# A change to a kernel

A Trainium2 kernel in raw Bass. Each change is traced through the code before it is run; then its result is given, and at the end why.

## The inputs

From the reference program:

~~~python
D_MODEL = 2048
BATCH = 1
SEQ = 256
DEPTH = 2
CHUNK = 64
N_MIXERS = 2
Q_BLOCK = 128
MLA_HEADS = 16
QK_NOPE = 128
QK_ROPE = 64
V_HEAD = 128
Q_LORA = 512
KV_LORA = 512
ROPE_THETA = 10000.0
MLA_QK = QK_NOPE + QK_ROPE
MLA_WIDTH = MLA_HEADS * V_HEAD
MLA_IN = Q_LORA + KV_LORA + QK_ROPE + MLA_WIDTH
ML_HEADS = 8
ML_QK = 128
ML_V = 256
ML_QK_WIDTH = ML_HEADS * ML_QK
ML_WIDTH = ML_HEADS * ML_V
CONV_W = 4
ML_IN = 2 * ML_QK_WIDTH + 2 * ML_WIDTH + 2 * ML_HEADS + ML_WIDTH
ALPHA = (2 * DEPTH) ** 0.25
BETA = (8 * DEPTH) ** -0.25
EPS = 1e-6
DEPTH_2 = 1
HEAD_DIM = 64
N_MIXERS_2 = 4
GROUP_WIDTH = D_MODEL // N_MIXERS_2
N_HEADS = GROUP_WIDTH // HEAD_DIM
NSA_KV_HEADS = 2
NSA_GQA = N_HEADS // NSA_KV_HEADS
CMP_LEN = 32
CMP_STRIDE = 16
SLC_LEN = 64
SLC_TOP = 16
WINDOW = 512
FORCE_BONUS = 1.0e3
N_BUCKETS = 32
MAX_DISTANCE = 1024
CONV_W_2 = 3
CHUNK_2 = 128
D_FF = -(-8 * D_MODEL // (3 * 256)) * 256
NEG_INF = -1.0e30
A_Q_COLS = N_HEADS * HEAD_DIM
def setup_inputs(seed=0):
    out = dict(first_inputs(seed))
    for name, value in second_inputs(seed + 1).items():
        if name != "x":
            out[name + "_2"] = value
    return out
def setup_inputs(seed=0):
    import zlib
    import numpy as np
    out = dict(_drawn_inputs(seed))
    spreads = {}
    factors = {'mla_q_norm': 8.0,
     'mla_kv_norm': 8.0,
     'ml_conv_b': 8.0,
     'ml_head_norm': 8.0,
     'q_gain_2': 4.564,
     'k_gain_2': 6.325}
    for name, (base, spread) in spreads.items():
        noise = np.random.default_rng([zlib.crc32(name.encode()), seed]).standard_normal(out[name].shape)
        drawn = base * np.exp(spread * noise) if base else spread * noise
        out[name] = __import__('jax').numpy.asarray(drawn.astype(out[name].dtype))
    for name, factor in factors.items():
        out[name] = (out[name] * factor).astype(out[name].dtype)
    return out
~~~

## The kernel

This version passes the check below. Parts that the changes do not touch are left out, as marked.

~~~python
from contextlib import ExitStack
import numpy as np
import concourse.bass as bass
from concourse import mybir
F32 = mybir.dt.float32
I32 = mybir.dt.int32
FR = mybir.dt.float32r
ALU = mybir.AluOpType
ACT = mybir.ActivationFunctionType
AX = mybir.AxisListType.X
T = 256
DM = 2048
# ... lines 13 to 20 left out
KO = 4
# ... lines 22 to 26 left out
    def t_blocks(src, blocks, rows, ko=0, row0=0):
# ... lines 28 to 66 left out
    for half in range(2):
# ... lines 68 to 77 left out
def pack_tiles(tiles):
    places, kinds, c = [], [tiles[0][3]], 0
    for t in tiles:
        w = tile_width(t)
        if c + w > HCOLS or t[3] != kinds[-1]:
            kinds.append(t[3])
            c = 0
        places.append((len(kinds) - 1, c))
        c += w
    if len(kinds) % 2:
        kinds.append("none")
# ... lines 89 to 94 left out
PCOL = {}
_n = 0
for _name, _w in [("q_norm", 4), ("kv_norm", 4), ("ln_w", 32), ("ln_b", 32), ("conv_w", 64), ("conv_b", 16),
                  ("head_norm", 16), ("norm_mix", 16), ("norm_ffn", 16), ("q_gain", 1), ("k_gain", 1),
                  ("cmp_pos", 64), ("conv2", 12), ("group_gain", 16), ("ib", 1), ("fb", 1), ("table", 8)]:
    PCOL[_name] = (_n, _w)
    _n += _w
NP = _n
CCOL = {}
_n = 0
for _name, _w in [("ident", 128), ("bones", 128), ("U", 128), ("mC", 256), ("mS", 384), ("tril", 128),
                  ("R12", 256), ("u", 128), ("v", 128), ("invf", 1), ("rowv", 1), ("ones", 128), ("J", 128),
# ... lines 107 to 115 left out
def constants():
# ... lines 117 to 127 left out
    put("mS", np.concatenate([strict, np.ones((128, 128)), strict], 1))
# ... lines 129 to 145 left out
    put("ones", np.ones((128, 128)))
# ... lines 147 to 149 left out
class Queue:
    def __init__(self, eng, sem):
        self.eng, self.sem, self.n, self.seen = eng, sem, 0, {}
    def wait(self, *toks):
        for t in toks:
            if t is None:
                continue
            if isinstance(t, list):
                self.wait(*t)
                continue
            s, v = t
            if self.seen.get(id(s), 0) < v:
                self.eng.wait_ge(s, v)
                self.seen[id(s)] = v
    def mark(self, ins):
        ins.then_inc(self.sem, 1)
        self.n += 1
# ... lines 167 to 172 stand in the diff
            return ctx.enter_context(nc.semaphore(name))
        top = [nc.sbuf_base + 31 & ~31]
        def sb(name, cols, dt=F32, at=None):
            if at is None:
                at = top[0]
                top[0] += -(-4 * cols // 32) * 32
            return nc.alloc_sbuf_tensor_at(name, [128, cols], dt, offset=at)
        pv = sb("pv", NP)
        cst = sb("cst", NC_)
        small = sb("small", 64)
        mu_acc = sb("mu_acc", 2 * T)
        mu, acc = mu_acc[:, 0:T], mu_acc[:, T:2 * T]
        X = sb("X", 4096)
        xh0 = top[0]
        XH = sb("XH", 4096, FR)
        xl0 = top[0]
        XL = sb("XL", 4096, FR)
# ... lines 190 to 195 left out
        AR = sb("AR", 21504, at=a0_)
        def ar(o, n):
            return AR[:, o:o + n]
        def ar_r(name, o, n):
            return sb(name, n, FR, at=a0_ + 4 * o)
        bank = [ctx.enter_context(nc.psum_tensor(f"bank{i}", [128, 512], F32)) for i in range(8)]
        PE = Queue(nc.tensor, sem("s_pe"))
        DV = Queue(nc.vector, sem("s_dve"))
        AC = Queue(nc.scalar, sem("s_act"))
# ... lines 205 to 207 left out
        s_cst, s_pv, s_pos, s_rv, s_bt, s_E, s_oh, s_sgu, s_out, s_fin = (
            sem(n) for n in ("s_cst", "s_pv", "s_pos", "s_rv", "s_bt", "s_E", "s_oh", "s_sgu", "s_out", "s_fin"))
        vec = {"ts": nc.vector.tensor_scalar, "tt": nc.vector.tensor_tensor,
               "stt": nc.vector.scalar_tensor_tensor, "copy": nc.vector.tensor_copy,
               "red": nc.vector.tensor_reduce, "recip": nc.vector.reciprocal,
               "memset": nc.vector.memset, "scan": nc.vector.tensor_tensor_scan,
               "bns": nc.vector.bn_stats, "bna": nc.vector.bn_aggr}
        def V_(name, *a, w=(), **k):
            DV.wait(*w)
            return DV.mark(vec[name](*a, **k))
        def V(name, *a, w=(), **k):
            DV.wait(DV.last())
            return V_(name, *a, w=w, **k)
        def A_(out_, in_, func, w=(), **k):
            AC.wait(*w)
            return AC.mark(nc.scalar.activation(out_, in_, func, **k))
        def A(out_, in_, func, w=(), **k):
            AC.wait(AC.last())
            return A_(out_, in_, func, w=w, **k)
        def mm(o, lhsT, rhs, start, stop):
            return nc.tensor.matmul(o, lhsT, rhs, start=start, stop=stop)
        def P(name, rows=128):
            o, w = PCOL[name]
            return pv[0:rows, o:o + w]
# ... lines 232 to 234 left out
        def blk(t, i, n=1):
            return t[:, i * T:(i + n) * T]
        def prev(d, i):
            return d[i] if i >= 0 else None
        def pipe(n, stages, filler=None, pieces=0, at=(0,)):
            slots, k, done = (n + len(stages) - 1) * len(at), 0, 0
            for step in range(n + len(stages) - 1):
                for s in range(len(stages) - 1, -1, -1):
                    if s in at:
                        k += 1
                        go(filler, pieces * k // slots - done)
# ... lines 246 to 248 left out
        def then(*gens):
            for g in gens:
                yield from g
        def go(gen, n=None):
            while gen is not None and (n is None or n > 0):
                if next(gen, "end") == "end":
                    return
                n = None if n is None else n - 1
# ... lines 257 to 316 left out
        def used(ins):
# ... lines 318 to 321 left out
            t = PE.mark(ins)
# ... lines 323 to 328 left out
        free = {i: None for i in range(8)}
        BIG = [0, 1, 2]
        turn = [0]
        def next_bank():
            b = BIG[turn[0] % len(BIG)]
            turn[0] += 1
            PE.wait(free[b])
            return b
# ... lines 337 to 342 left out
        def proj(n_blocks, xh, xl, nk, evac, ko=0, rdy=None, pre=None):
            last = {}
            kb = [0, 1, 2, 3]
            at = {}
            for n, k in tile_order(n_blocks, nk, ko):
                if k == 0:
                    if n < ko:
                        at[n] = kb[n]
                        PE.wait(free[kb[n]])
                    else:
                        at[n] = next_bank()
                if rdy is not None:
                    PE.wait(rdy[k])
                wt = take()
                ins = mul(bank[at[n]][:, 0:T], wt, blk(xh, k), blk(xl, k), k == 0, k == nk - 1)
                t = used(ins)
                if k == nk - 1:
                    last[n] = t or PE.mark(ins)
                    if n == ko - 1 and pre is not None:
                        pre()
                    if n >= ko:
                        free[at[n]] = evac(n, bank[at[n]][:, 0:T], last[n])
                    elif n == ko - 1:
                        for m in range(ko):
                            free[at[m]] = evac(m, bank[at[m]][:, 0:T], last[m])
                if k % 4 == 3:
                    yield
        def proj_tm(n_blocks, xh, xl, nk, width, evac, every=4):
            for n in range(n_blocks):
                bs = [next_bank(), next_bank()]
                for k in range(nk):
                    wh, wl = take()
                    for tb in range(2):
                        o = bank[bs[tb]][:, 0:width]
                        s = slice(k * T + tb * 128, k * T + (tb + 1) * 128)
                        mm(o, xh[:, s], wh, k == 0, False)
                        mm(o, xh[:, s], wl, False, False)
                        ins = mm(o, xl[:, s], wh, False, k == nk - 1)
                    t = used(ins)
                    if k % every == every - 1 and k < nk - 1:
                        yield
                tk = t or PE.mark(ins)
                for tb in range(2):
                    free[bs[tb]] = evac(n, tb, bank[bs[tb]], tk)
                yield
        ones = C("ones")
        ident = C("ident")
        def total(src, w, n=1, b=4):
            PE.wait(free[b], *w)
            for k in range(n):
                ins = mm(bank[b][:, 0:T], ones, src[:, k * T:(k + 1) * T], k == 0, k == n - 1)
            return PE.mark(ins)
        def rstd(dst, src, n, eps_col, w=()):
            o = CCOL["eps"][0] + eps_col
            rows = dst.shape[0]
            A(dst, src, ACT.Ln, scale=1.0 / n, bias=cst[0:rows, o:o + 1], w=w)
            return A(dst, dst, ACT.Exp, scale=-0.5)
        def halves(src, hi, lo, w=(), scale=None):
            if scale is None:
                t = A_(hi, src, ACT.Copy, w=w)
# ... lines 403 to 408 stand in the diff
                nc.scalar.wait_ge(DV.sem, DV.n)
                nc.scalar.wait_ge(AC.sem, AC.n)
                nc.scalar.dma_start(dumps[name], ap).then_inc(s_out, 16)
                dump_n[0] += 1
                nc.scalar.wait_ge(s_out, 16 * dump_n[0])
                t = AC.mark(nc.scalar.activation(small[:, 63:64], cst[:, 0:1], ACT.Copy))
                DV.wait(t)
                PE.wait(t)
        for q in range(4):
            nc.sync.dma_start(X[:, q * 1024:(q + 1) * 1024], dr["x"][:, q * 1024:(q + 1) * 1024]).then_inc(s_x[q], 16)
# ... lines 419 to 424 left out
        nc.scalar.dma_start(pv[:, :], dr["pv"][:, :]).then_inc(s_pv, 16)
        nc.scalar.dma_start(cst[:, :], dr["cst"][:, :]).then_inc(s_cst, 16)
        t_cst, t_pv = (s_cst, 16), (s_pv, 16)
        rdy = {}
        for q in range(4):
            s = slice(q * 1024, (q + 1) * 1024)
            t = halves(X[:, s], XH[:, s], XL[:, s], w=[(s_x[q], 16)])
            if q == 0:
                pump()
            for k in range(4 * q, 4 * q + 4):
                rdy[k] = t
        Vt, Z = ar(0, 4096), ar(4096, 4096)
        CH, CL, KH, KL = (ar_r(n, 8192 + 1024 * i, 1024) for i, n in enumerate(("CH", "CL", "KH", "KL")))
        qr = [ar(12288, 1024), ar(13312, 1024)]
        krm = ar(14336, 2048)
        cos, sin = ar(16384, 256), ar(16640, 256)
        Pm = [ar(16896 + 384 * i, 384) for i in range(2)]
        PT = [ar(17664 + 384 * i, 384) for i in range(2)]
        gt = [ar(18432 + 256 * i, 256) for i in range(2)]
        rt = [ar(18944 + 256 * i, 256) for i in range(2)]
        posf, ang, tmp = ar(19712, 256), ar(19968, 256), ar(20224, 256)
        rsx, rsy = ar(20480, 256), ar(20736, 256)
        ko_ = ar(20992, 512)
        qn = sb("QN", 4096, at=xh0)
        kn = sb("KN", 4096, at=xl0)
        cq, ckv, sqc, krT, kr12 = ar(0, 1024), ar(1024, 1024), ar(2048, 1024), AR[0:64, 3072:3328], ar(3328, 512)
        def ev_c(n, ps, tk):
# ... lines 452 to 460 stand in the diff
        V("copy", posf, posi[:, :], w=[(s_pos, 16)])
        o = CCOL["invf"][0]
        V("ts", ang, posf, cst[:, o:o + 1], None, ALU.mult)
        two_pi = 2 * np.pi
        p1 = float(np.float32(6.28125))
        p2 = float((np.float32(two_pi - 6.28125).view(np.uint32) & np.uint32(0xFFFFF000)).view(np.float32))
        p3 = float(np.float32(two_pi - p1 - p2))
        magic = 12582912.0
        V("ts", tmp, ang, float(1.0 / two_pi), magic, ALU.mult, ALU.add)
        V("ts", tmp, tmp, magic, None, ALU.subtract)
        for p in (p1, p2, p3):
            V("stt", ang, tmp, -p, ang, ALU.mult, ALU.add)
        V("ts", tmp, ang, 3.1415925, -3.1415925, ALU.min, ALU.max)
        t_sin = A_(sin, tmp, ACT.Sin, w=[DV.last()])
        V("stt", ang, ang, -1.0, ang, ALU.mult, ALU.min)
# ... lines 476 to 508 stand in the diff
        t_grp = {}
        def mla_groups():
            for g in range(4):
                yield from proj(2, CH, CL, 4, lambda n, ps, tk: A_(qr[n][:, g * T:(g + 1) * T], ps, ACT.Copy, w=[tk]))
                x1, x2 = (qr[n][:, g * T:(g + 1) * T] for n in range(2))
                V("tt", rt[0], x2, sin, ALU.mult, w=[AC.last()])
                V_("tt", rt[1], x1, sin, ALU.mult)
                V("tt", x1, x1, cos, ALU.mult)
                V("tt", x1, x1, rt[0], ALU.subtract)
                V("tt", x2, x2, cos, ALU.mult)
                V("tt", x2, x2, rt[1], ALU.add)
                yield from proj(4, CH, CL, 4, lambda n, ps, tk: A_(blk(qn, 4 * g + n), ps, ACT.Copy, w=[tk]))
                yield from proj(4, KH, KL, 4, lambda n, ps, tk: V_("copy", blk(kn, 4 * g + n), ps, w=[tk]))
                yield from proj_tm(1, KH, KL, 4, 512, lambda n, tb, ps, tk:
                                   A_(Vt[:, tb * 2048 + g * 512:tb * 2048 + (g + 1) * 512], ps[:, :], ACT.Copy,
                                      w=[tk]))
                t_grp[g] = [AC.last(), DV.last()]
        DV.wait(PE.last(), t_z)
        AC.wait(PE.last(), DV.last())
        PE.wait(t_cn)
        gen = mla_groups()
        while 0 not in t_grp:
            go(gen, 1)
# ... lines 532 to 534 left out
        tk_s, tk_e, tk_r, tk_t, tk_c, tk_o, tk_n, tk_h, tk_g, rdy = ({} for _ in range(10))
        def st_scores(h):
            while h // 4 not in t_grp:
                go(gen, 1)
# ... lines 539 to 542 left out
            k = [blk(kn, h), blk(krm, 2 * i), blk(krm, 2 * i + 1)]
# ... lines 544 to 548 left out
            tk_s[h] = PE.mark(mm(S[:, 256:384], C("u", 1), C("v", 1), False, True))
        def st_max(h):
            S, m = bank[3 + h % 2], mx[h % 2]
            V_("red", m[:, 0:1], S[:, 0:128], AX, ALU.max, w=[tk_s[h], prev(tk_e, h - 2)])
            V_("red", m[:, 1:2], S[:, 128:384], AX, ALU.max)
            tk_n[h] = V("ts", m, m, -sc, None, ALU.mult)
        def st_exp(h):
            S, m = bank[3 + h % 2], mx[h % 2]
            A_(Pm[h % 2][:, 0:128], S[:, 0:128], ACT.Exp, scale=sc, bias=m[:, 0:1], accum_out=ss[h % 2][:, 0:1],
               w=[tk_n[h], prev(tk_t, h - 2), prev(tk_r, h - 2)])
            tk_e[h] = A_(Pm[h % 2][:, 128:384], S[:, 128:384], ACT.Exp, scale=sc, bias=m[:, 1:2],
# ... lines 560 to 566 left out
        def st_turn(h):
            b, p = bank[5 + h % 2], Pm[h % 2]
            PE.wait(free[5 + h % 2], tk_r[h])
            for j in range(3):
                ins = nc.tensor.transpose(b[:, 128 * j:128 * j + 128], p[:, 128 * j:128 * j + 128], ident)
            tk_t[h] = PE.mark(ins)
        def st_copy(h):
            tk_c[h] = free[5 + h % 2] = A_(PT[h % 2], bank[5 + h % 2][:, 0:384], ACT.Copy,
                                           w=[tk_t[h], prev(tk_o, h - 2)])
        def st_pv(h):
            PE.wait(tk_c[h], free[7])
            mm(bank[7][:, 0:T], Vt[:, h * 128:(h + 1) * 128], PT[h % 2][:, 0:256], True, False)
            tk_o[h] = PE.mark(mm(bank[7][:, 128:T], Vt[:, 2048 + h * 128:2048 + (h + 1) * 128],
                                 PT[h % 2][:, 256:384], False, True))
        def st_gate(h):
            tk_g[h] = free[7] = V_("tt", gt[h % 2], bank[7][:, 0:T], blk(Z, h), ALU.mult,
                                   w=[tk_o[h], prev(tk_h, h - 2), t_z])
            rdy[h] = halves(gt[h % 2], blk(XH, h), blk(XL, h), w=[tk_g[h], tk_o[h]])
            tk_h[h] = rdy[h]
        nc.scalar.preload_act_table_set("natural_log_exp_and_others")
        pipe(16, [st_scores, st_max, st_exp, st_norm, st_turn, st_copy, st_pv, st_gate], gen, 92, (0, 4, 6))
        go(gen)
        dump("cos", cos)
        dump("qn", qn[:, :])
        dump("V", Vt)
        def ev_res(D):
            def ev(n, ps, tk):
                t = V_("stt", blk(D, n), blk(X, n), ALPHA, ps, ALU.mult, ALU.add, w=[tk])
                if n == 0:
                    V("copy", acc[:, :], blk(D, 0))
                else:
# ... lines 598 to 607 stand in the diff
                s = slice(q * 1024, (q + 1) * 1024)
# ... lines 609 to 645 stand in the diff
        AC.wait(DV.last())
        nc.scalar.dma_start(E8, dr["late"][0:8, 766:1790]).then_inc(s_E, 16)
        ocw, ocb = PCOL["conv_w"][0], PCOL["conv_b"][0]
        def ev_conv(n, ps, tk):
            y = blk(QK, n)
            cw = lambda i: pv[:, ocw + 16 * i + n:ocw + 16 * i + n + 1]
            V_("ts", y, ps, cw(3), pv[:, ocb + n:ocb + n + 1], ALU.mult, ALU.add, w=[tk])
            for s in (1, 2, 3):
                t = V("stt", y[:, s:T], ps[:, 0:T - s], cw(3 - s), y[:, s:T], ALU.mult, ALU.add)
            A_(y, y, ACT.Silu, w=[t])
            return t
        go(proj(16, XH, XL, 16, ev_conv, ko=KO, rdy=rdy))
        t_qk = AC.last()
        ip, fp, ab, e1, lf, Fc, ai, Mx, one8 = (AR[0:8, 12544 + i * T:12544 + (i + 1) * T] for i in range(9))
        oib, ofb = PCOL["ib"][0], PCOL["fb"][0]
        def ev_gates(n, ps, tk):
            V_("ts", ip, ps[0:8, :], pv[0:8, oib:oib + 1], None, ALU.add, w=[tk])
            return V_("ts", fp, ps[32:40, :], pv[0:8, ofb:ofb + 1], None, ALU.add)
        go(proj(1, XH, XL, 16, ev_gates))
        vp = proj_tm(4, XH, XL, 16, 512, lambda n, tb, ps, tk:
                     A_(Vm[:, tb * 2048 + n * 512:tb * 2048 + (n + 1) * 512], ps[:, :], ACT.Copy, w=[tk]))
        nc.scalar.preload_act_table_set("natural_log_exp_and_others")
        go(vp, 1)
        V("stt", ab, fp, -1.0, fp, ALU.mult, ALU.min)
        A(e1, ab, ACT.Exp, w=[DV.last()])
        t = A(e1, e1, ACT.Ln, bias=cst[0:8, CCOL["ones"][0]:CCOL["ones"][0] + 1])
        go(vp, 1)
        V("ts", lf, fp, 0.0, None, ALU.min)
        V("tt", lf, lf, e1, ALU.subtract, w=[t])
        V("memset", one8, 1.0)
        V("scan", Fc, one8, lf, 0.0, ALU.mult, ALU.add)
        V("tt", ai, ip, Fc, ALU.subtract)
        V("scan", Mx, ai, ai, 0.0, ALU.max, ALU.max)
        V("ts", GR[:, 0:T], Mx, -1.0, None, ALU.mult)
        t_gr = V("tt", GR[:, T:2 * T], GR[:, 0:T], Fc, ALU.subtract)
        go(vp, 2)
        PE.wait(t_gr, free[5])
        nc.tensor.transpose(bank[5][:, 0:8], ai[:, 0:128], ident[0:8, 0:8])
        tk = PE.mark(nc.tensor.transpose(bank[5][:, 8:16], ai[:, 128:256], ident[0:8, 0:8]))
        aT = small[:, 0:16]
        t_aT = free[5] = V("copy", aT, bank[5][:, 0:16], w=[tk])
        go(vp)
        t_v = AC.last()
# ... lines 689 to 695 left out
        t0, t1, t2, t3, t4, t5, t6, t7, t8 = ({} for _ in range(9))
        mC = C("mC")
        def m0(h):
            PE.wait(free[3], t_gr, (s_E, 16))
            t0[h] = PE.mark(mm(bank[3][:, 0:512], E8[:, 128 * h:128 * (h + 1)], GR, True, True))
        def m1(h):
            D = Dt[h % 2]
# ... lines 703 to 705 left out
            t1[h] = PE.mark(mm(bank[4][:, 256:384], k[:, 128:256], q[:, 128:256], True, True))
            V_("tt", D[:, 0:256], bank[3][:, 0:256], mC, ALU.add, w=[t0[h]])
            t2[h] = V_("tt", D[:, 256:384], bank[3][:, 128:256], mC[:, 0:128], ALU.add)
            A_(D[:, 0:256], D[:, 0:256], ACT.Exp, bias=aT[:, h:h + 1], w=[t2[h], t_aT])
            A_(D[:, 256:384], D[:, 256:384], ACT.Exp, bias=aT[:, 8 + h:9 + h])
            t4[h] = A_(cap[h % 4], bank[3][:, 256:512], ACT.Exp, w=[prev(t6, h - 4)])
            free[3] = t4[h]
        def m3(h):
            t3[h] = free[4] = V_("stt", At[h % 2], bank[4][:, 0:384], dk, Dt[h % 2], ALU.mult, ALU.mult,
                                 w=[t1[h], t4[h], prev(t5, h - 2)])
        def m4(h):
            N, a = bank[5 + h % 2], At[h % 2]
            PE.wait(t3[h], free[5 + h % 2], free[7])
# ... lines 719 to 722 left out
            mm(bank[7][:, 0:T], ones, a[:, 0:256], True, False)
            t5[h] = PE.mark(mm(bank[7][:, 128:T], ones, a[:, 256:384], False, True))
        def m5(h):
            r, hv = rcp[h % 2], HN[:, 512 * h:512 * (h + 1)]
            V_("tt", r, bank[7][:, 0:T], cap[h % 4], ALU.max, w=[t5[h]])
            t6[h] = free[7] = V("stt", r, bank[7][:, 0:T], -1.0, r, ALU.mult, ALU.max)
# ... lines 729 to 732 left out
            t7[h] = A_(sqh[h % 2], hv, ACT.Square, w=[DV.last(), prev(t8, h - 2)])
        def m6(h):
            PE.wait(t7[h], free[2])
            mm(bank[2][:, 0:T], ones, sqh[h % 2][:, 0:T], True, False)
            t8[h] = PE.mark(mm(bank[2][:, 0:T], ones, sqh[h % 2][:, T:2 * T], False, True))
        def m7(h):
            t = free[2] = rstd(rsh[h % 2], bank[2][:, 0:T], 256, 0, w=[t8[h], DV.last()])
            on = PCOL["head_norm"][0] + 2 * h
            for c in range(2):
                hb = HN[:, 512 * h + c * T:512 * h + (c + 1) * T]
                V_("stt", hb, hb, pv[:, on + c:on + c + 1], rsh[h % 2], ALU.mult, ALU.mult, w=[t])
        def ev_o(n, ps, tk):
            t = A_(blk(O, n), ps, ACT.Exp, scale=-1.0, w=[tk])
            V_("ts", blk(O, n), blk(O, n), 1.0, None, ALU.add, w=[t])
# ... lines 747 to 749 left out
        op_ = proj(16, XH, XL, 16, ev_o)
        DV.wait(PE.last())
        pipe(8, [m0, m1, m3, m4, m5, m6, m7], op_, 64, (0, 1, 4, 6))
        go(op_)
        BIG[:] = [0, 1, 2]
        dump("HN", HN)
        dump("O", O)
# ... lines 757 to 759 left out
        rdy, tq = {}, {}
        def ev_z(n, ps, tk):
            e, h_ = ez[n % 3], hz[n % 3]
            r = A_(e, ps, ACT.Silu, w=[tk, prev(tq, n - 3)])
            tq[n] = V_("tt", e, e, blk(O, n), ALU.mult, w=[r])
            t = V("tt", h_, e, blk(HN, n), ALU.mult)
            rdy[n] = halves(h_, blk(HH, n), blk(HL, n), w=[t])
            return r
        nc.scalar.preload_act_table(ACT.Silu)
        AC.wait(DV.last(), PE.last())
# ... lines 770 to 777 stand in the diff
        WK = 14848
        U_, CV, sgw, sgb = ar(WK + 3872, 1024), ar(WK + 4896, 1024), ar(10752, 1024), mu_acc
# ... lines 780 to 802 stand in the diff
            t = free[5] = V("tt", rv, bank[5][0:8, 0:383], hot[0:8, 383:766], ALU.add, w=[tk, (s_oh, 16)])
            SP.wait(t)
            nc.sync.dma_start(dr["rv"][:, :], rv).then_inc(s_rv, 16)
        def band_in():
            SP.wait((s_rv, 16))
            DV.wait((s_rv, 16))
# ... lines 809 to 815 stand in the diff
                tk = PE.mark(mm(bank[b][:, :], C("J"), BR[:, 512 * i:512 * (i + 1)], True, True))
                free[b] = V_("copy", BT[:, 512 * i:512 * (i + 1)], bank[b][:, :], w=[tk])
        p1_ = proj(8, XH, XL, 16, lambda n, ps, tk: V_("tt", blk(RAW, n), ps, rsP, ALU.mult, w=[tk]),
                   ko=KO, rdy=rdy, pre=pre_rs)
        go(p1_, 16)
        band_out()
        go(p1_, 8)
        band_in()
        go(p1_)
        PE.wait(t_rs[0], free[7])
        nc.tensor.transpose(bank[7][:, 0:128], rsP[:, 0:128], ident)
        tk = PE.mark(nc.tensor.transpose(bank[7][:, 128:256], rsP[:, 128:256], ident))
        free[7] = t_rst = V("copy", rsT, bank[7][:, 0:256:128], w=[tk])
        AC.wait(t_rst)
# ... lines 830 to 832 left out
        pvs = proj_tm(1, XH, XL, 16, 280, ev_vsw)
        go(pvs, 2)
        band_turn()
        go(pvs)
        A(GA, GA, ACT.Exp, scale=-1.0, w=[DV.last()])
        V("ts", GA, GA, 1.0, None, ALU.add, w=[AC.last()])
# ... lines 839 to 841 left out
        for tb, c in ((1, 0), (0, 2)):
            for j in range(2):
                V("copy", gx3[:, :, c + j], ga3[tb][:, :, 1 + j])
        V("copy", gx3[:, :, 4], ga3[1][:, :, 0])
# ... lines 846 to 853 left out
        for i in range(2):
            src = blk(RAW, 4 + i)
            win = bass.AP(src.tensor, src.offset, [list(src.ap[0]), [1, 32], [16, 15]])
            opos = PCOL["cmp_pos"][0] + 32 * i
            posb = pv[:, opos:opos + 32].rearrange("p (l o) -> p l o", o=1).broadcast_to([128, 32, 15])
            V("tt", zb[i].rearrange("p (l n) -> p l n", l=32), win, posb, ALU.add, w=[PE.last()])
        t_zb = DV.last()
        def ev_d(n, ps, tk):
            if n >= 4:
                return V_("tt", DK[:, (n - 4) * T:(n - 3) * T], ps, rsP, ALU.mult, w=[tk])
            for half in range(2):
                sl = slice(64 * half, 64 * half + 64)
                h = 2 * n + half
# ... lines 867 to 869 left out
        def d_and_cmp():
            for b in range(8):
                yield from proj(1, XH, XL, 16, lambda n, ps, tk: ev_d(b, ps, tk))
                PE.wait(t_zb, free[3])
                i = b // 4
                for l in range(8 * b % 32, 8 * b % 32 + 8):
                    ins = mm(bank[3][:, 16 * i:16 * i + 15], take(), zb[i][:, 15 * l:15 * l + 15], l == 0, l == 31)
                    tu = used(ins)
                tk_cmp[b] = tu or PE.mark(ins)
        dp = d_and_cmp()
        tt_ = None
        for pr in (0, 2, 6):
            t = A(sq6, RAW[:, pr * T:(pr + 2) * T], ACT.Square, w=[tt_, DV.last()])
            go(dp, 3)
            PE.wait(t, free[7])
            tt_ = PE.mark(mm(bank[7][:, :], obones, sq6, True, True))
            t = free[7] = rstd(rs6, bank[7][:, :], 64, 0, w=[tt_, DV.last()])
            go(dp, 3)
            for j in range(2):
                n = pr + j
                src = blk(RAW, n)
                if n < 4:
                    og = PCOL["q_gain"][0]
                    for g in range(2):
                        sl = slice(64 * g, 64 * g + 64)
                        V_("stt", QZ[sl, (n + 4 * g) * T:(n + 4 * g + 1) * T], src[sl, :], pv[sl, og:og + 1],
                           rs6[sl, j * T:(j + 1) * T], ALU.mult, ALU.mult, w=[t])
                else:
                    og = PCOL["k_gain"][0]
                    V_("stt", src, src, pv[:, og:og + 1], rs6[:, j * T:(j + 1) * T], ALU.mult, ALU.mult, w=[t])
# ... lines 900 to 903 left out
        free[3] = t_ge = AC.last()
# ... lines 905 to 910 left out
        ins = mm(bank[3][0:15, 128:256], ge[:, 16:31], take(), True, True)
# ... lines 912 to 918 left out
        tk = PE.mark(mm(bank[3][:, 256:271], obones, sqk_, True, True))
        t = free[3] = rstd(sqk_, bank[3][:, 256:271], 64, 0, w=[tk])
        og = PCOL["k_gain"][0]
# ... lines 922 to 929 left out
        def spatial_gating():
# ... lines 931 to 944 left out
            t_r = AC.last()
# ... lines 946 to 958 left out
            for j in range(4):
                b = next_bank()
                PE.wait(t)
                for c in range(2):
                    ins = mm(bank[b][:, c * 256:(c + 1) * 256], CV[:, c * 512 + j * 128:c * 512 + (j + 1) * 128],
# ... lines 964 to 968 left out
                for half in range(2):
                    sl = slice(64 * half, 64 * half + 64)
                    bias = sgb[sl, 128 * j:128 * (j + 1)].rearrange("p (o q) -> p o q", o=1)
# ... lines 972 to 1045 left out
        AC.wait(DV.last(), PE.last())
        DV.wait(AC.last(), PE.last())
        cp = gating_projections()
        pipe(8, [d0, d1, d2, d3_, d4, d5, d6], cp, 38, (0, 3, 5))
        SP.wait(g5[7], t_rs[0])
# ... lines 1051 to 1064 left out
        def a0(h):
# ... lines 1066 to 1073 left out
            n1[h] = PE.mark(mm(Y1[:, 272:279], q[:, 0:128], kcn_[:, 0:7], True, True))
        def a1(h):
# ... lines 1076 to 1079 left out
            V_("stt", r2(SX[i], 2), r2(X1[:, 0:512], 2), ds, r2(bt, 1).broadcast_to([128, 2, 256]), ALU.mult,
               ALU.add, w=[n1[h], prev(n5, h - 4)])
            V_("stt", r2(SY[i], 2), r2(Y1[:, 0:256], 2), ds, r2(bt[:, 128:256], 1).broadcast_to([128, 2, 128]),
               ALU.mult, ALU.add)
            V_("stt", SC[i][:, 0:15], Y1[:, 256:271], ds, bt[:, 31:256:16], ALU.mult, ALU.add)
            V_("stt", SC[i][:, 16:23], Y1[:, 272:279], ds, bt[:, 128 + 31:256:16], ALU.mult, ALU.add)
            free[3] = free[4] = DV.last()
            m = nm[i]
            V("red", m[:, 0:2], r2(SX[i], 2), AX, ALU.max)
            V_("red", m[:, 2:4], r2(SY[i], 2), AX, ALU.max)
            V_("red", m[:, 4:5], SC[i][:, 0:15], AX, ALU.max)
            V_("red", m[:, 5:6], SC[i][:, 16:23], AX, ALU.max)
            n2[h] = V("ts", m, m, -1.0, None, ALU.mult)
        def a2(h):
            i = h % 4
            for s, ap in enumerate(seg(h)):
                n3[h] = A_(ap, ap, ACT.Exp, bias=nm[i][:, s:s + 1], accum_out=sm[i][:, s:s + 1], w=[n2[h]])
        def a3(h):
# ... lines 1098 to 1101 left out
            for s, ap in enumerate(seg(h)):
                if s != 4:
                    n4[h] = V_("ts", ap, ap, sm[i][:, s:s + 1], None, ALU.mult)
        def a4(h):
# ... lines 1106 to 1112 left out
            n5[h] = PE.mark(nc.tensor.transpose(bank[6][0:15, 384:512], SC[i][:, 0:15], ident))
        def a5(h):
            i = h % 2
            A_(PA[i][:, 0:384], bank[5][:, 0:384], ACT.Copy, w=[n5[h], prev(n6, h - 2)])
            free[5] = A_(PC[i][0:7, 0:128], bank[5][0:7, 384:512], ACT.Copy)
            A_(PA[i][:, 384:768], bank[6][:, 0:384], ACT.Copy)
            n7[h] = free[6] = A_(PC[i][0:15, 128:256], bank[6][0:15, 384:512], ACT.Copy)
        def a6(h):
            i = h % 2
            Ob = bank[7]
            PE.wait(free[7], n7[h])
            mm(Ob[:, 0:256], VSW[:, 0:128], PA[i][:, 0:256], True, False)
            mm(Ob[:, 128:256], VSW[:, 256:384], PA[i][:, 256:384], False, False)
            mm(Ob[:, 0:256], VSW[:, 128:256], PA[i][:, 384:640], False, False)
            mm(Ob[:, 128:256], VSW[:, 384:512], PA[i][:, 640:768], False, False)
            mm(Ob[:, 0:128], vc[0:7, :], PC[i][0:7, 0:128], False, False)
            n6[h] = PE.mark(mm(Ob[:, 128:256], vc[0:15, :], PC[i][0:15, 128:256], False, True))
        def a7(h):
# ... lines 1131 to 1150 stand in the diff
        rsF = ar(21248, 256)
        onf = PCOL["norm_ffn"][0]
        tsx, rdf = {}, {}
        def ev_x3(n, ps, tk):
            r = V_("tt", blk(X, n), blk(X, n), ps, ALU.add, w=[tk])
            A_(sqx[n % 2], blk(X, n), ACT.Square, w=[r, prev(tsx, n - 2)])
            t = AC.last()
            rdf[n] = halves(blk(X, n), blk(FH, n), blk(FL, n), scale=pv[:, onf + n:onf + n + 1])
            if n == 0:
                tsx[n] = V("copy", acc[:, :], sqx[0], w=[t])
            else:
                tsx[n] = V("tt", acc[:, :], acc[:, :], sqx[n % 2], ALU.add, w=[t])
            return r
        wo = proj(16, XH, XL, 16, ev_x3, ko=KO, rdy=rdy)
        def gn_and_out():
            assert 7 in n2
            for g in range(3):
                yield from group_norm(g)
            for _ in range(12):
                next(wo)
                yield
        AC.wait(PE.last(), DV.last())
        DV.wait(AC.last(), PE.last())
        nsa_fill = then(spatial_gating(), bp, gn_and_out())
        pipe(8, [a0, a1, a2, a3, a4, a5, a6, a7], nsa_fill, 56, (0, 4, 6))
        go(nsa_fill)
        dump("MIX", MIX)
        for _ in group_norm(3):
            pass
        DV.wait(PE.last(), AC.last())
        AC.wait(DV.last())
        go(wo)
        dump("x3", X[:, :])
        def pre_rf():
            tk = total(acc, [tsx[15]])
            free[4] = t = rstd(rsF, bank[4][:, 0:T], DM, 0, w=[tk])
            DV.wait(t)
            nc.scalar.preload_act_table(ACT.Silu)
# ... lines 1189 to 1193 left out
        def ev_f(half):
            def ev(n, ps, tk):
                i = n // 2
                ii = i + NB * half
                if n % 2 == 0:
                    r = V_("tt", sg[i % 2], ps, rsF, ALU.mult, w=[tk])
                    tsg[ii] = A_(sg[i % 2], sg[i % 2], ACT.Silu, w=[r])
# ... lines 1201 to 1204 left out
                tfu[ii] = rda[i] = halves(u, blk(AH, i), blk(AL, i), w=[t])
# ... lines 1206 to 1209 left out
        def ev_down(half):
            def ev(n, ps, tk):
                if half == 0:
                    return V_("tt", blk(X, n), blk(X, n), ps, ALU.add, w=[tk])
                t = V_("tt", blk(OUT, n), blk(X, n), ps, ALU.add, w=[tk])
                AC.wait(t)
# ... lines 1216 to 1219 left out
        for half in range(2):
            AC.wait(PE.last())
            DV.wait(PE.last())
            if half == 0:
                go(proj(2 * NB, FH, FL, 16, ev_f(0), ko=KO, rdy=rdf, pre=pre_rf))
            else:
                go(proj(2 * NB, FH, FL, 16, ev_f(1)))
            go(proj(16, AH, AL, NB, ev_down(half), ko=KO, rdy=rda))
# ... lines 1228 to 1242 left out
    for (src, k, cols, kind), (hf, c) in zip(tiles, places):
# ... lines 1244 to 1301 left out
~~~

## The check

Each version is built for the chip and then run in the instruction-level simulator with its race detector on. The run must end, and the outputs must be finite and agree with the reference within bounds. A version can fail by a data race, a semaphore race, a deadlock, NaN or inf, wrong values, a read of memory that it has not written, or a refusal by the build. The simulator fills memory that was never written with NaN and refuses most reads of bytes that still belong to an earlier tile. The race detector takes semaphore waits and drains, with what follows from them, as order. Queue order serves between TensorE's matmuls and transposes, except in the row-tile case below; on another engine it does not order a compute instruction's write after an earlier compute instruction's read, whatever the distance. It also counts as data races, when nothing orders them, two engines on one PSUM bank and 32-partition quadrant, reads included; two matmuls from different row tiles of one tiling mode into one bank and quadrant; and two Pool instructions in which different Q7 cores both read or both write the same 16 partitions, the cores being counted from each operand's start partition. A wait on an engine's compute instruction covers its earlier compute instructions. Most reads of SBUF or PSUM bytes last written under another tensor's name are refused, padding included.

## Change 1, to the kernel above

~~~diff
--- before.py
+++ after.py
@@ -167,6 +167,14 @@
         return (self.sem, self.n)
     def last(self):
         return (self.sem, self.n) if self.n else None
+class Ahead(dict):
+    def __init__(self, work, n):
+        super().__init__()
+        self.work, self.n, self.made = work, n, 0
+    def __getitem__(self, k):
+        while self.made <= k + self.n and next(self.work, "end") != "end":
+            self.made += 1
+        return super().__getitem__(k)
 def build(nc, dr, out, dumps):
     with ExitStack() as ctx:
         def sem(name):
@@ -403,6 +411,16 @@
                 return V_("tt", lo, src, hi.bitcast(F32), ALU.subtract, w=[t])
             t = A_(hi, src, ACT.Copy, scale=scale, w=w)
             return V_("stt", lo, src, scale, hi.bitcast(F32), ALU.mult, ALU.subtract, w=[t])
+        def scaled_halves(src, gains, rs, hi, lo, t):
+            th, out_ = {}, []
+            for i in range(5):
+                if i < 4:
+                    t2 = V_("stt", blk(src, i), blk(src, i), gains[:, i:i + 1], rs, ALU.mult, ALU.mult, w=[t])
+                    th[i] = A_(blk(hi, i), blk(src, i), ACT.Copy, w=[t2])
+                if i > 0:
+                    out_.append(V_("tt", blk(lo, i - 1), blk(src, i - 1), blk(hi, i - 1).bitcast(F32),
+                                   ALU.subtract, w=[th[i - 1]]))
+            return out_
         dump_n = [0]
         def dump(name, ap):
             if name in dumps:
@@ -452,9 +470,8 @@
             if n == 8:
                 return V_("copy", krT, ps[0:64, :], w=[tk])
             return V_("copy", (cq if n < 4 else ckv)[:, n % 4 * T:(n % 4 + 1) * T], ps, w=[tk])
-        go(proj(9, XH, XL, 16, ev_c, ko=KO, rdy=rdy))
-        t_c = DV.last()
-        zp = proj(16, XH, XL, 16, lambda n, ps, tk: A_(blk(Z, n), ps, ACT.Silu, w=[tk]))
+        cp_ = proj(9, XH, XL, 16, ev_c, ko=KO, rdy=rdy)
+        go(cp_, 20)
         DV.wait(t_cst, t_pv)
         AC.wait(t_cst, t_pv)
         PE.wait(t_cst, t_pv)
@@ -476,33 +493,52 @@
         V("ts", ang, ang, float(np.pi / 2), None, ALU.add)
         t_cos = A_(cos, ang, ACT.Sin, w=[DV.last()])
         DV.wait(t_cos)
+        V("memset", krm, 0.0)
         nc.scalar.preload_act_table_set("natural_log_exp_and_others")
-        for src, rs, g, hi, lo in ((cq, rsx, "q_norm", CH, CL), (ckv, rsy, "kv_norm", KH, KL)):
-            t = A(sqc, src, ACT.Square, w=[t_c, PE.last()])
-            go(zp, 3)
-            tk = total(sqc, [t], 4)
-            free[4] = t = rstd(rs, bank[4][:, 0:T], 512, 0, w=[tk])
-            for k in range(4):
-                s = slice(k * T, (k + 1) * T)
-                t2 = V_("stt", src[:, s], src[:, s], P(g)[:, k:k + 1], rs, ALU.mult, ALU.mult, w=[t])
-                t_cn = halves(src[:, s], hi[:, s], lo[:, s], w=[t2])
-            go(zp, 3)
-        PE.wait(free[5])
+        go(cp_)
+        t_c = DV.last()
+        raw_z = [0]
+        def ev_zm(n, ps, tk):
+            if raw_z[0] == n:
+                raw_z[0] += 1
+                return A_(blk(Z, n), ps, ACT.Copy, w=[tk])
+            return A_(blk(Z, n), ps, ACT.Silu, w=[tk])
+        zp = proj(16, XH, XL, 16, ev_zm)
+        sqc2 = ar(8192 + 4096, 1024)
+        t_sq_ = [A_(q, src, ACT.Square, w=[t_c, PE.last()]) for q, src in ((sqc, cq), (sqc2, ckv))]
+        go(zp, 2)
+        PE.wait(free[5], t_c)
         mm(bank[5][:, 0:T], C("R12", 64)[:, 0:128], krT, True, True)
         tk = PE.mark(mm(bank[5][:, T:2 * T], C("R12", 64)[:, 128:256], krT, True, True))
+        t_tot = [total(sqc, [t_sq_[0]], 4, 4), total(sqc2, [t_sq_[1]], 4, 6)]
+        t_rs_ = [rstd(rs, bank[b][:, 0:T], 512, 0, w=[t_]) for rs, b, t_ in zip((rsx, rsy), (4, 6), t_tot)]
+        free[4], free[6] = t_rs_
+        go(zp, 4)
+        scaled_halves(cq, P("q_norm"), rsx, CH, CL, t_rs_[0])
+        go(zp, 4)
+        t_cn = scaled_halves(ckv, P("kv_norm"), rsy, KH, KL, t_rs_[1])[3]
+        go(zp, 4)
         free[5] = V("copy", kr12, bank[5][:, :], w=[tk])
-        V("memset", krm, 0.0)
-        V("tt", rt[0], kr12[:, 0:T], cos, ALU.mult)
-        V("tt", rt[1], kr12[:, T:2 * T], sin, ALU.mult)
+        kr1, kr2 = kr12[:, 0:T], kr12[:, T:2 * T]
+        V("tt", rt[0], kr1, cos, ALU.mult)
+        V_("tt", rt[1], kr2, sin, ALU.mult)
         V("tt", ko_[:, 0:T], rt[0], rt[1], ALU.subtract)
-        V("tt", rt[0], kr12[:, 0:T], sin, ALU.mult)
-        V("tt", rt[1], kr12[:, T:2 * T], cos, ALU.mult)
+        go(zp, 4)
+        V("tt", rt[0], kr1, sin, ALU.mult)
+        V_("tt", rt[1], kr2, cos, ALU.mult)
         V("tt", ko_[:, T:2 * T], rt[0], rt[1], ALU.add)
+        go(zp, 4)
+        DV.wait(DV.last())
         for i in range(4):
             for half in range(2):
-                V("copy", krm[32 * i:32 * i + 32, (2 * i + half) * T:(2 * i + half + 1) * T],
-                  ko_[32 * i:32 * i + 32, half * T:(half + 1) * T])
+                V_("copy", krm[32 * i:32 * i + 32, (2 * i + half) * T:(2 * i + half + 1) * T],
+                   ko_[32 * i:32 * i + 32, half * T:(half + 1) * T])
         t_krm = DV.last()
+        go(zp, 4)
+        nc.scalar.preload_act_table(ACT.Silu)
+        n_raw = raw_z[0]
+        raw_z[0] = -1
+        A(Z[:, 0:n_raw * T], Z[:, 0:n_raw * T], ACT.Silu)
         go(zp)
         t_z = AC.last()
         dump("Z", Z)
@@ -598,10 +634,11 @@
                     V("tt", acc[:, :], acc[:, :], blk(D, n), ALU.add)
                 return t
             return ev
-        def layer_norm(layer, D, SQ, gain):
+        def layer_norm(layer, D, SQ, gain, after=None):
             tk = total(acc, [DV.last()])
             V("ts", mu[:, :], bank[4][:, 0:T], -1.0 / DM, None, ALU.mult, w=[tk])
             free[4] = DV.last()
+            nc.scalar.preload_act_table_set("natural_log_exp_and_others")
             toks = []
             m3_ = mu[:, :].rearrange("p (o t) -> p o t", o=1).broadcast_to([128, 4, T])
             for q in range(4):
@@ -609,37 +646,44 @@
                 d4 = D[:, s].rearrange("p (c t) -> p c t", c=4)
                 t = V_("tt", d4, d4, m3_, ALU.add, w=[DV.last()] if q == 0 else [])
                 toks.append(A_(SQ[:, s], D[:, s], ACT.Square, w=[t]))
+            t = V_("tt", SQ[:, 2048:3072], SQ[:, 2048:3072], SQ[:, 3072:4096], ALU.add, w=[toks[3]])
+            toks[2] = t
             PE.wait(free[4])
-            for k in range(16):
+            for k in range(12):
                 PE.wait(toks[k // 4])
-                ins = mm(bank[4][:, 0:T], ones, blk(SQ, k), k == 0, k == 15)
+                ins = mm(bank[4][:, 0:T], ones, blk(SQ, k), k == 0, k == 11)
             tk = PE.mark(ins)
-            t = free[4] = rstd(mu[:, :], bank[4][:, 0:T], DM, 0, w=[tk, DV.last()])
+            t_r = free[4] = rstd(mu[:, :], bank[4][:, 0:T], DM, 0, w=[tk, DV.last()])
             ow, ob = PCOL["ln_w"][0] + 16 * layer, PCOL["ln_b"][0] + 16 * layer
-            ready, th = {}, {}
             AC.wait(PE.last())
-            for k in range(18):
-                if k < 16:
-                    t2 = V_("stt", blk(D, k), blk(D, k), pv[:, ow + k:ow + k + 1], mu[:, :], ALU.mult, ALU.mult,
-                            w=[t])
-                    t3 = A_(blk(X, k), blk(D, k), ACT.Identity, bias=pv[:, ob + k:ob + k + 1], w=[t2])
-                    if gain is None:
-                        th[k] = A_(blk(XH, k), blk(D, k), ACT.Identity, bias=pv[:, ob + k:ob + k + 1])
-                    else:
-                        og = PCOL[gain][0]
-                        th[k] = A(blk(XH, k), blk(X, k), ACT.Copy, scale=pv[:, og + k:og + k + 1])
-                j = k - 2
-                if j >= 0:
-                    hi = blk(XH, j).bitcast(F32)
-                    if gain is None:
-                        ready[j] = V_("tt", blk(XL, j), blk(X, j), hi, ALU.subtract, w=[th[j]])
-                    else:
-                        ready[j] = V_("stt", blk(XL, j), blk(X, j), pv[:, og + j:og + j + 1], hi, ALU.mult,
-                                      ALU.subtract, w=[th[j]])
+            def chunks():
+                th = {}
+                for k in range(18):
+                    if k < 16:
+                        t2 = V_("stt", blk(D, k), blk(D, k), pv[:, ow + k:ow + k + 1], mu[:, :], ALU.mult,
+                                ALU.mult, w=[t_r])
+                        A_(blk(X, k), blk(D, k), ACT.Identity, bias=pv[:, ob + k:ob + k + 1], w=[t2])
+                        if gain is None:
+                            th[k] = A_(blk(XH, k), blk(D, k), ACT.Identity, bias=pv[:, ob + k:ob + k + 1])
+                        else:
+                            og = PCOL[gain][0]
+                            th[k] = A(blk(XH, k), blk(X, k), ACT.Copy, scale=pv[:, og + k:og + k + 1])
+                    j = k - 2
+                    if j >= 0:
+                        hi = blk(XH, j).bitcast(F32)
+                        if gain is None:
+                            ready[j] = V_("tt", blk(XL, j), blk(X, j), hi, ALU.subtract, w=[th[j]])
+                        else:
+                            ready[j] = V_("stt", blk(XL, j), blk(X, j), pv[:, og + j:og + j + 1], hi, ALU.mult,
+                                          ALU.subtract, w=[th[j]])
+                        if after is not None:
+                            after(j, th[j])
+                    if k != 1:
+                        yield
+            ready = Ahead(chunks(), 2)
             return ready
         go(proj(16, XH, XL, 16, ev_res(ar(0, 4096)), ko=KO, rdy=rdy))
         rdy = layer_norm(0, ar(0, 4096), ar(4096, 4096), None)
-        dump("x1", X[:, :])
         QK, Vm, O, HN = ar(0, 4096), ar(4096, 4096), ar(8192, 4096), ar(12288, 4096)
         E8 = AR[0:8, 15360:16384]
         GR = AR[0:8, 20992:21504]
@@ -770,8 +814,6 @@
         DV.wait(PE.last(), AC.last())
         go(proj(16, XH, XL, 16, ev_z))
         go(proj(16, HH, HL, 16, ev_res(ar(8192, 4096)), ko=KO, rdy=rdy))
-        rdy = layer_norm(1, ar(8192, 4096), ar(12288, 4096), "norm_mix")
-        dump("x2", X[:, :])
         MIX = ar(0, 4096)
         QZ, RAW, BT, VSW, DVt, DQ, DK = (ar(4096, 2048), ar(6144, 2048), ar(8192, 2048), ar(10240, 512),
                                          ar(10752, 1024), ar(11776, 2048), ar(13824, 1024))
@@ -780,23 +822,33 @@
         kcn, vc, GX, GA, sqk, ge, rsP, rsT = (ar(WK + 6080, 16), AR[0:15, WK + 6096:WK + 6224],
                                               ar(WK + 6224, 48), ar(WK + 6272, 48), ar(WK + 6320, 16),
                                               ar(WK + 6336, 32), ar(WK + 6368, 256), ar(WK + 6624, 2))
-        SQ2 = ar(8192, 4096)
-        AC.wait(DV.last(), PE.last())
-        DV.wait(AC.last(), PE.last())
-        for q in range(4):
-            s = slice(q * 1024, (q + 1) * 1024)
-            t = A_(SQ2[:, s], X[:, s], ACT.Square, w=[AC.last()])
-        t_acc = V("red", acc[:, :], SQ2.rearrange("p (c t) -> p t c", c=16), AX, ALU.add, w=[t])
-        t_rs = {}
+        SQ2, SQ3, t_sq, t_rs = ar(12288, 1024), ar(13312, 1024), {}, {}
+        def squares(j, tok):
+            if j % 4 < 3:
+                return
+            q = j // 4
+            xq = X[:, q * 1024:(q + 1) * 1024]
+            if q == 0:
+                t_sq[0] = A_(SQ2, xq, ACT.Square, w=[tok, DV.last(), PE.last()])
+            else:
+                t = t_sq[3] = A_(SQ3, xq, ACT.Square, w=[tok, t_sq[q - 1]])
+                if q < 3:
+                    t_sq[q] = V_("tt", SQ2, SQ2, SQ3, ALU.add, w=[t, t_sq[0], t_sq[q - 1]])
         def pre_rs():
-            tk = total(acc, [t_acc])
+            PE.wait(free[4], t_sq[2])
+            for k in range(8):
+                if k == 4:
+                    PE.wait(t_sq[3])
+                ins = mm(bank[4][:, 0:T], ones, blk(SQ2 if k < 4 else SQ3, k % 4), k == 0, k == 7)
+            tk = PE.mark(ins)
             free[4] = t_rs[0] = rstd(rsP, bank[4][:, 0:T], DM, 0, w=[tk])
             DV.wait(t_rs[0])
+        rdy = layer_norm(1, ar(8192, 4096), ar(12288, 4096), "norm_mix", squares)
         hot = ar(11776 + 512, 766)
         rv = AR[0:8, 13824:13824 + 383]
         BR = ar(WK, 2048)
         def band_out():
-            AC.wait(t_acc)
+            AC.wait(t_rs[0])
             nc.scalar.dma_start(hot[0:32, :], dr["late"][:, 0:766]).then_inc(s_oh, 16)
             PE.wait((s_oh, 16), free[5])
             tk = PE.mark(mm(bank[5][0:8, 0:383], P("table", 32), hot[0:32, 0:383], True, True))
@@ -809,7 +861,7 @@
             band = bass.AP(dr["rv"].tensor, 0, [[1, 128], [383, 8], [1, 256]])
             nc.sync.dma_start(BR.rearrange("p (h k) -> p h k", h=8), band).then_inc(s_bt, 16)
         def band_turn():
-            PE.wait((s_bt, 16), t_acc)
+            PE.wait((s_bt, 16))
             for i in range(4):
                 b = 5 + i % 2
                 PE.wait(free[b])
@@ -1131,20 +1183,27 @@
             g = h // 4
             sl = slice(64 * g, 64 * g + 64)
             free[7] = V_("copy", MIX[sl, (12 + h % 4) * T:(13 + h % 4) * T], bank[7][sl, 0:256], w=[n6[h]])
+            if h >= 4:
+                gn3[h - 4] = A_(blk(CV, h - 4), blk(MIX, 8 + h), ACT.Square, w=[free[7], DV.last(), PE.last()])
         rdy = {}
-        gsq = [U_, CV]
+        gn3 = {}
         def group_norm(g):
             og = PCOL["group_gain"][0]
-            sq = gsq[g % 2]
+            sq = U_ if g < 3 else CV
             ac_, rs_ = ar(10752 + 512 * (g % 2), 256), ar(11008 + 512 * (g % 2), 256)
-            t = A_(sq, MIX[:, g * 1024:(g + 1) * 1024], ACT.Square, w=[DV.last(), PE.last()])
-            t = V_("red", ac_, sq.rearrange("p (c t) -> p t c", c=4), AX, ALU.add, w=[t, AC.last()])
-            yield
-            tk = total(ac_, [t])
-            t = free[4] = rstd(rs_, bank[4][:, 0:T], 512, 0, w=[tk, DV.last()])
-            for k in range(4 * g, 4 * g + 4):
-                t2 = V_("stt", blk(MIX, k), blk(MIX, k), pv[:, og + k:og + k + 1], rs_, ALU.mult, ALU.mult, w=[t])
-                rdy[k] = halves(blk(MIX, k), blk(XH, k), blk(XL, k), w=[t2])
+            b = next_bank() if g < 3 else 4
+            if g < 3:
+                t = A_(sq, MIX[:, g * 1024:(g + 1) * 1024], ACT.Square, w=[DV.last(), PE.last()])
+                t = V_("red", ac_, sq.rearrange("p (c t) -> p t c", c=4), AX, ALU.add, w=[t])
+                yield
+                tk = total(ac_, [t], 1, b)
+            else:
+                tk = total(sq, [gn3[j] for j in range(4)], 4, b)
+            t = free[b] = rstd(rs_, bank[b][:, 0:T], 512, 0, w=[tk, DV.last()])
+            q = slice(g * 1024, (g + 1) * 1024)
+            for i, t in enumerate(scaled_halves(MIX[:, q], pv[:, og + 4 * g:og + 4 * g + 4], rs_, XH[:, q],
+                                                XL[:, q], t)):
+                rdy[4 * g + i] = t
             yield
         FH, FL = ar_r("FH", 11264, 4096), ar_r("FL", 15360, 4096)
         sqx = [ar(19456 + 256 * i, 256) for i in range(2)]
~~~

### Trace

1. The diff in order.
 - `Ahead`: a dict that pulls a generator on lookup.
 - `scaled_halves`: four blocks, DVE scale, ACT hi, DVE lo.
 - MLA prologue: `cp_` split at 20 yields; `krm` memset earlier; `ev_zm` stores raw Z; `sqc2` at AR 12288; totals in banks 4 and 6.
 - `layer_norm`: table preload, 12 matmuls for 16, chunks made lazily, an `after` hook.
 - `squares`/`pre_rs`: SQ2 at 12288, SQ3 at 13312, bank 4.
 - `band_out`/`band_turn`: `t_acc` waits replaced or dropped.
 - `a7`/`group_norm`: `gn3` squares into CV, `next_bank()` for g < 3.

2. `Ahead` counts. `chunks` yields for every k except 1, so made = 1 is k=0, made = 2 is k=2, made = m is k=m, j=m-2. `ready[0]` runs until made = 3, so j=0 and 1 exist. `ready[7]` reaches made = 10, j=8. `ready[14]` reaches 17, j=15. `ready[15]` gets "end" and finds its key. `chunks` stores with `ready[j] =`, which does not call `__getitem__`, and `ready` is bound before the first pull. No KeyError and no re-entry.

3. `scaled_halves`. Does DVE read `blk(src, i-1)` before its own write has landed? The subtract waits `th[i-1]`, ACT, which waited `t2` of that block, so the order is transitive. All four lo tokens are appended (i = 1..4), and `[3]` covers the rest, including the hi writes.

4. MLA start. `cp_` has 9*4 = 36 yields; 20 covers four interleaved blocks and block 4. `ev_c` reads no constants. The rotary code writes 16384..16896 and 19712..20480, none of it cq, ckv or krT. `t_c = DV.last()` is taken after the second `go(cp_)`, so it covers krT from n == 8. `PE.wait(free[5], t_c)` precedes the krT matmuls, and PE has waited the constants.

5. `sqc2` = AR 12288..13312, the later `qr[0]`. Its Square waits `t_c`; PE reads it in `total(sqc2, ..., 4, 6)`; the later ACT write to `qr` follows `AC.wait(PE.last(), DV.last())`. Bank 6 is read by `rstd`, whose token goes into `free[6]`, and `st_turn` waits that. The DVE in-place scaling of cq waits `t_rs_[0]`, an ACT token later than both Squares.

6. Raw Z. The zp pulls before the switch are 2+4+4+4+4+4+4 = 26. Blocks 0..5 are evacuated (24 yields), block 6 is at k=7. `raw_z[0]` is 6, so Silu runs on `Z[:, 0:1536]` after `AC.wait(AC.last())`. Then `raw_z[0] = -1`, so n=6 takes the Silu branch. No block is done twice or missed. `t_z` follows.

7. Rotation. `V_("tt", rt[1], kr2, sin)` follows a `V` that waited the kr12 copy. In the second round, `V("tt", rt[0], ...)` waits the first ko_ operation, which read rt[1], so the unguarded rt[1] write is ordered. The eight `V_` copies into disjoint parts of krm follow `DV.wait(DV.last())`, after both ko_ halves and the memset. Each input and output starts on the same quadrant.

8. `layer_norm` sum. `SQ[:, 2048:3072] += SQ[:, 3072:4096]` waits `toks[3]`; `toks[2] = t` makes k = 8..11 wait for it. Sixteen blocks are counted once. `rstd` writes mu after `DV.last()`, which covers the mean subtractions. `t_r` is a separate name, so lazy chunks do not pick up a rebound `t`.

9. Lazy chunks against reuse. Layer 0: `ev_conv` writes QK = AR 0..4096, which is D. Its first evacuation follows `rdy[15]`, so all chunks are issued. Is the ACT read of D ordered before the DVE write? The subtract for j=15 waited `th[15]`, the last ACT reader of D. The E8 DMA goes to 15360, outside D and SQ, and ACT has waited PE. Nothing writes mu in the window.

10. `squares`. q=0 comes at j=3 and waits `th[3]`, which comes after the X write of block 3, plus DVE and PE for the old SQ bytes. q=1: SQ3 is written, then `SQ2 += SQ3` waits `t` and `t_sq[0]`. q=2: the SQ3 rewrite waits `t_sq[1]`, the DVE reader; the add waits `t_sq[1]` too. q=3: the rewrite waits `t_sq[2]`, and `t_sq[3]` is its token. `pre_rs` waits `t_sq[2]` for k < 4 and `t_sq[3]` from k = 4. Each X block is summed once. Could an ACT wait on `PE.last()` deadlock? It names a matmul already issued whose waits point to earlier work, so no cycle forms.

11. Band code. `hot` is AR 12288..13054, inside SQ2. Is `t_rs[0]` set when `band_out` runs? The four ko blocks make 16 yields, and `pre()` comes before the sixteenth. `AC.wait(t_rs[0])` covers PE's reads, and PE had waited `t_sq[2]`, covering the DVE reads. rv at 13824 lies in SQ3; `DV.wait(t_rs[0])` covers it. `band_turn` no longer waits `t_acc`: BT at 8192 is now old D, whose ACT readers DVE has waited through `th`. DVE's VSW write at 10240 comes after its own wait on `th[15]`. The removed full waits leave RAW at 6144, whose older PE readers precede the layer-norm total that DVE waited.

12. `a7`. h=4 squares `blk(MIX, 12)`: rows 0-63 written at h=0, rows 64-127 just now, both covered by `free[7]`. h=7 gives block 15, CV block 3. Is CV still needed by spatial gating? `a7(4)` is at step 11, when 56*33//45 = 41 filler pieces have run. `gn_and_out` has 6+12 = 18 yields, leaving 38 for the earlier fillers if the 56 is exact. Spatial gating comes first among them, and the Square waits `DV.last()` and `PE.last()`. Part of that generator is left out, so this rests on the count. The previous group norm also used CV inside this pipe.

13. `group_norm`. For g < 3, U_ is rewritten after `DV.last()`, covering the previous reduce. The dropped `AC.last()` was the same token as `t`. The bank from `next_bank()` is held over one yield, but the fillers are sequential and `wo` starts only after g=2, waiting `free[b]`. For g = 3, `wo` holds banks 0..3 open, and the code takes bank 4. `gn3[0..3]` exist by then. Reusing rs_ waits `DV.last()`. `enumerate(scaled_halves(..., t))` takes `t` before rebinding. XH blocks 12..15 are written after the total's PE token, past earlier PE reads. Later `sqx` over CV follows `AC.wait(DV.last())` after `DV.wait(PE.last(), AC.last())`.

14. Legality. New operations are PSUM reads by ACT and DVE, fp32 matmuls of at most 512 columns, and SBUF slices. The order of `take()` calls is unchanged.

15. No fault is found. The riskiest new access is ACT's Square into CV during the attention pipe, closed by `w=[free[7], DV.last(), PE.last()]` and the filler count; next is SQ2 under `hot`, closed by `AC.wait(t_rs[0])`. The forecast is a pass, with residual doubt on the left-out lines.

Verdict before the run: it passes the check (chance of passing: 86 in 100).

### Result

The version passed the check.

## Why change 1 passed

A near version failed with a data race:

~~~text
RaceCondition: Single-core race (core 0)
READ(AR_59) without proper synchronization with prior op WRITE(AR_59) which is DVE instruction #45, but this READ is only synchronized with DVE instructions through #41.
Prior Instruction I-740 : DVE TensorCopy wait:S[s_pe]>=21 out=[dt.float32@AR_59_set+3072:[[21504, 64], [1, 256]]] in=[dt.float32@bank1_set:[[512, 64], [1, 256]]]  update:S[s_dve]++1
Current Instruction I-776 :  PE Matmult out=[dt.float32@bank5_set:[[512, 128], [1, 256]]] in=[dt.float32@AR_59_set+3072:[[21504, 64], [1, 256]], dt.float32@cst_50_set+1152:[[1926, 64], [1, 128]]] start_tensor_calc=True stop_tensor_calc=True tile_size=(64, 128) tile_position=(0, 0) 
~~~

From that version to this one:

~~~diff
--- before.py
+++ after.py
@@ -508,5 +508,5 @@
         t_sq_ = [A_(q, src, ACT.Square, w=[t_c, PE.last()]) for q, src in ((sqc, cq), (sqc2, ckv))]
         go(zp, 2)
-        PE.wait(free[5])
+        PE.wait(free[5], t_c)
         mm(bank[5][:, 0:T], C("R12", 64)[:, 0:128], krT, True, True)
         tk = PE.mark(mm(bank[5][:, T:2 * T], C("R12", 64)[:, 128:256], krT, True, True))
@@ -1187,10 +1187,10 @@
                 gn3[h - 4] = A_(blk(CV, h - 4), blk(MIX, 8 + h), ACT.Square, w=[free[7], DV.last(), PE.last()])
         rdy = {}
-        gsq, gn3 = [U_, CV], {}
+        gn3 = {}
         def group_norm(g):
             og = PCOL["group_gain"][0]
-            sq = gsq[g % 2]
+            sq = U_ if g < 3 else CV
             ac_, rs_ = ar(10752 + 512 * (g % 2), 256), ar(11008 + 512 * (g % 2), 256)
-            b = next_bank()
+            b = next_bank() if g < 3 else 4
             if g < 3:
                 t = A_(sq, MIX[:, g * 1024:(g + 1) * 1024], ACT.Square, w=[DV.last(), PE.last()])
~~~

The place most easily broken is the early rotation of `krT`. The old order ran both `total` calls before those matmuls. Each total waited an ACT Square that had itself waited `t_c`, so `PE.wait(free[5])` was enough. The change puts the two matmuls ahead of the totals, so that cover is gone. `PE.wait(free[5], t_c)` restores it: `t_c = DV.last()` is taken after `go(cp_)`, so it covers the `n == 8` copy into `krT`.

The near version had only `PE.wait(free[5])`. Its message names the pair: a DVE TensorCopy from bank1, #45, writing AR+3072 on 64 partitions, and a PE Matmult into bank5 reading it, ordered only through #41. Those are `krT` and the first `R12` matmul. The deciding rule is the check's: waits, with what follows from them, give order between engines. The Trainium skill, on its page "Trainium Architecture — The Big Picture", agrees: the engines run in parallel and synchronize only through semaphores.

The near version differs at two more places, which its message does not show (not run alone). `sq = U_ if g < 3 else CV` keeps group 1's square out of CV while `a7` fills it with `gn3` squares. `b = next_bank() if g < 3 else 4` keeps group 3's total out of the banks where `wo` holds open sums.

On a chip. No chip run of this version is shown, and a pass in the simulator leaves that open.

The trace in hindsight. The forecast was right. Step 4 decided it: `t_c` covers `krT`, and PE waits for it before the matmuls. That is exactly the near version's missing order, although step 15 ranked CV and `hot` as riskier. Recounted: 36 and 26 yields, six raw blocks, 56*33//45 = 41, and 18 yields in `gn_and_out`. Step 12 leaned on the filler count with part of `spatial_gating` left out, and step 13 took `wo` to hold banks 0 to 3 from a `tile_order` that is not printed. The pass settles both for the simulator only.

To carry over. When a TensorE read is hoisted above work whose waits covered its operand indirectly, check that PE now waits a token taken after the last write of that operand. When squares are kept in a scratch buffer across a pipeline, check which filler still writes that buffer.
